# A change to a kernel

A Trainium2 kernel in raw Bass. Each change is traced through the code before it is run; then its result is given, and at the end why.

## The inputs

From the reference program:

~~~python
D_MODEL = 1024
BATCH = 1
SEQ = 1024
DEPTH = 1
DEC_BATCH = 1
DEC_SEQ = 64
PAST_LEN = 1024
CHUNK = 64
NORM_EPS = 1e-6
LOG_FLOOR = 1e-30
HG_HEADS = 4
HG_DK = 128
HG_DV = 128
HG_KW = HG_HEADS * HG_DK
HG_W = HG_HEADS * HG_DV
GLA_HEADS = 4
GLA_DK = 64
GLA_DV = 128
GLA_KW = GLA_HEADS * GLA_DK
GLA_W = GLA_HEADS * GLA_DV
GLA_GATE_RANK = 16
GLA_GATE_NORM = 16.0
IN_SPLITS = (HG_KW, HG_KW, HG_W, HG_W, GLA_KW, GLA_KW, GLA_W, GLA_W, GLA_GATE_RANK, D_MODEL, D_MODEL)
IN_COLS = sum(IN_SPLITS)
N_GROUPS = 4
EXPERTS_PER_GROUP = 8
N_EXPERTS = N_GROUPS * EXPERTS_PER_GROUP
TOPK_IN_GROUP = 2
D_EXPERT = 512
MOE_BLOCK = 128
kernel_name = 'hybrid_hgrn2_gla_hmoe_stream_step'
_drawn_inputs = setup_inputs
def setup_inputs(seed: int = 0) -> dict:
    key = jax.random.key(seed)
    ks = jax.random.split(key, 32)
    f32 = jnp.float32
    def nrm(k, shape, scale):
        return jax.random.normal(k, shape, f32) * scale
    D = D_MODEL
    return {
        'x_prompt': nrm(ks[0], (BATCH, SEQ, D), 1.0),
        'x_sample': nrm(ks[1], (DEC_BATCH, DEC_SEQ, D), 1.0),
        'c_prompt': nrm(ks[2], (BATCH, D), 1.0),
        'c_sample': nrm(ks[3], (DEC_BATCH, D), 1.0),
        'state_hgrn': nrm(ks[4], (DEPTH, DEC_BATCH, HG_HEADS, HG_DK, HG_DV), 0.5),
        'state_gla': nrm(ks[5], (DEPTH, DEC_BATCH, GLA_HEADS, GLA_DK, GLA_DV), 2.0),
        'w_ada': nrm(ks[6], (DEPTH, D, 6 * D), 0.5 * D ** -0.5),
        'b_ada': nrm(ks[7], (DEPTH, 6 * D), 0.02),
        'norm_mix': 1.0 + nrm(ks[8], (DEPTH, D), 0.02),
        'norm_ffn': 1.0 + nrm(ks[9], (DEPTH, D), 0.02),
        'w_in': nrm(ks[10], (DEPTH, D, IN_COLS), D ** -0.5),
        'hg_lb': nrm(ks[11], (DEPTH, HG_KW), 0.5),
        'hg_onorm': 1.0 + nrm(ks[12], (DEPTH, HG_DV), 0.02),
        'w_gk2': nrm(ks[13], (DEPTH, GLA_GATE_RANK, GLA_KW), GLA_GATE_RANK ** -0.5),
        'b_gk': nrm(ks[14], (DEPTH, GLA_KW), 0.1),
        'gla_onorm': 1.0 + nrm(ks[15], (DEPTH, GLA_DV), 0.02),
        'w_br_a': nrm(ks[16], (DEPTH, HG_W, D), HG_W ** -0.5),
        'w_br_b': nrm(ks[17], (DEPTH, GLA_W, D), GLA_W ** -0.5),
        'w_out': nrm(ks[18], (DEPTH, D, D), D ** -0.5),
        'w_rg': nrm(ks[19], (DEPTH, D, N_GROUPS), D ** -0.5),
        'b_rg': nrm(ks[20], (DEPTH, N_GROUPS), 0.01),
        'w_re': nrm(ks[21], (DEPTH, D, N_EXPERTS), D ** -0.5),
        'b_re': nrm(ks[22], (DEPTH, N_EXPERTS), 0.01),
        'w_e_gate': nrm(ks[23], (DEPTH, N_EXPERTS, D, D_EXPERT), D ** -0.5),
        'w_e_up': nrm(ks[24], (DEPTH, N_EXPERTS, D, D_EXPERT), D ** -0.5),
        'w_e_down': nrm(ks[25], (DEPTH, N_EXPERTS, D_EXPERT, D), D_EXPERT ** -0.5),
        'norm_final': 1.0 + nrm(ks[26], (D,), 0.02),
    }
def setup_inputs(seed=0):
    import zlib
    import numpy as np
    out = dict(_drawn_inputs(seed))
    spreads = {}
    factors = {'state_hgrn': 8.0,
     'norm_ffn': 5.388,
     'hg_onorm': 8.0,
     'gla_onorm': 8.0,
     'b_rg': 8.0,
     'b_re': 8.0,
     'norm_final': 2.776}
    for name, (base, spread) in spreads.items():
        noise = np.random.default_rng([zlib.crc32(name.encode()), seed]).standard_normal(out[name].shape)
        drawn = base * np.exp(spread * noise) if base else spread * noise
        out[name] = __import__('jax').numpy.asarray(drawn.astype(out[name].dtype))
    for name, factor in factors.items():
        out[name] = (out[name] * factor).astype(out[name].dtype)
    return out
~~~

## The kernel

This version passes the check below. Parts that the changes do not touch are left out, as marked.

~~~python
from contextlib import ExitStack
from dataclasses import dataclass
from typing import Callable
import numpy as np
import concourse.bass as bass
from concourse import mybir
F32 = mybir.dt.float32
F32R = mybir.dt.float32r
BF16 = mybir.dt.bfloat16
I32 = mybir.dt.int32
U32 = mybir.dt.uint32
ALU = mybir.AluOpType
ACT = mybir.ActivationFunctionType
AX = mybir.AxisListType
P = 128
D = 1024
# ... lines 17 to 19 left out
T = T_PROMPT + T_SAMPLE
NT = T_PROMPT // P
TILES = [(i * P, P) for i in range(NT)] + [(T_PROMPT, T_SAMPLE)]
COLS = [(0, 364), (364, 364), (728, 360)]
DV = 128
# ... lines 25 to 32 left out
NL = len(HALVES)
# ... lines 34 to 61 left out
    def sem(self, name):
        s = self.nc.alloc_semaphore(f"{self.name}_{name}")
        self.sems.append(s)
        return s
# ... lines 66 to 101 left out
def condition(nc, a, s, h, h_hi, h_lo, ident, eps, spaces):
# ... lines 103 to 111 left out
    x = [s.over(f"rows{t}", "t1", 4096 * t, [P, D]) for t in range(NT)] + [s.over("rows_last", "lr", 0, [P, D])]
# ... lines 113 to 118 left out
    hf = [s.over(f"hf_{name}{i}", name, 2 * T * i, [P, T // 2]) for name in ("ke", "qe", "v1") for i in range(2)]
    c_cols, stat, scale, shift = spaces["c_cols"], spaces["stat"], spaces["scale"], spaces["shift"]
    norm_cols = spaces["norm_cols"]
    p_x = [spaces[x][:, :, :].rearrange("p a (k n) -> p (a k) n", n=P) for x in ("p_sc", "p_o")]
    p_small, p_turn = spaces["p_tok"][:, 0:P], spaces["p_tok"][:, 2 * P:].rearrange("p (j n) -> p j n", n=P)
    p_ada = [spaces["p_tok"][:, P:2 * P], spaces["p_u"][:, 0:P]]
# ... lines 125 to 138 left out
    def rows_of(t):
        t0, n = TILES[t]
        return (a["x_prompt"][0, t0:t0 + n, :] if t < NT else a["x_sample"][0]), n
# ... lines 142 to 196 left out
    def keep_turned_act(act, t):
        t0, n = TILES[t]
        act.wait_ge(x_turned, t + 1)
        nc.scalar.activation(xT[:, 0:KD // 2, t0:t0 + n], p_x[t % 2][:, 0:KD // 2, 0:n], ACT.Copy).then_inc(turned_act, 1)
# ... lines 201 to 233 left out
    def affine(act, part, blocks=(0, HK)):
# ... lines 235 to 237 left out
        for i in range(part * HK + blocks[0], part * HK + blocks[1]):
# ... lines 239 to 241 left out
            for t0, n, g in THIRDS[c]:
                m = nc.scalar.activation(hf[i % NHF][:, t0 - COLS[c][0]:t0 - COLS[c][0] + n], xT[:, k, t0:t0 + n], ACT.Identity,
# ... lines 244 to 246 left out
        V = nc.vector
# ... lines 248 to 250 left out
        V.scalar_tensor_tensor(out=q[3], in0=q[0], scalar=EPS, in1=q[2], op0=ALU.add, op1=ALU.mult).then_inc(rstd_dve, 1)
        dve.wait_ge(rstd_dve, 3 * i + 1)
        V.scalar_tensor_tensor(out=q[4], in0=q[3], scalar=-0.5, in1=q[2], op0=ALU.mult, op1=ALU.mult).then_inc(rstd_dve, 1)
        dve.wait_ge(rstd_dve, 3 * i + 2)
        V.scalar_tensor_tensor(out=q[5], in0=q[4], scalar=1.5, in1=q[2], op0=ALU.add, op1=ALU.mult).then_inc(rstd_dve, 1)
# ... lines 256 to 261 left out
    def keep_turned_dve(dve, t):
        t0, n = TILES[t]
        dve.wait_ge(x_turned, t + 1)
        nc.vector.tensor_copy(xT[:, KD // 2:KD, t0:t0 + n], p_x[t % 2][:, KD // 2:KD, 0:n]).then_inc(turned_dve, 1)
    def keep_ada(dve, j):
# ... lines 267 to 269 left out
        for r in range(4):
            rr = slice(32 * r, 32 * r + 2)
            m = nc.vector.tensor_tensor(mod[rr, j, :], p_ada[place[j] % 2][rr, :], mod[rr, j, :], ALU.add)
        m.then_inc(ada_kept, 1)
    def set_affine(dve, half):
        dve.wait_ge(mod_turned, half + 1)
        ks = slice(half * (KD // 2), (half + 1) * (KD // 2))
# ... lines 277 to 282 left out
        V = nc.vector
        dve.wait_ge(c_act, 3)
        V.scalar_tensor_tensor(out=c_tmp[:, :], in0=small[0:2 * KD, :], scalar=0.0, in1=c_tmp[:, :],
                               op0=ALU.min, op1=ALU.subtract).then_inc(c_dve, 1)
# ... lines 287 to 373 left out
def mixers(nc, a, h, h_hi, h_lo, m_hi, m_lo, merged, ident, mod_d, mix_d, gate_d, outs, consts, ahead):
    UNITS = [("gla", 0), ("gla", 1), ("hg", 0), ("hg", 1), ("hg", 2), ("hg", 3)]
    NU, NC = len(UNITS), len(COLS)
    SUB = [2 if kind == "gla" else 1 for kind, _ in UNITS]
# ... lines 378 to 383 left out
    N_HG = [total([int(x) for x in HG], u) for u in range(NU + 1)]
    J0, X0, H0, G0 = ([total(per, u) for u in range(NU + 1)] for per in (NS, [NT * n for n in SUB], SUB, NX))
    N_GLA = [u - N_HG[u] for u in range(NU + 1)]
# ... lines 387 to 399 left out
    def filling(u):
        groups = []
        if u + 1 < NU:
# ... lines 403 to 405 left out
    def filled(u, j):
        groups = filling(u)
        if u + 1 == NU:
# ... lines 409 to 412 left out
    for u_ in range(NU):
# ... lines 414 to 418 left out
        of = u if name[0] == "x" else u + 1
        return next(j for j in range(NS[u]) if ((of, name), NC - 1) in filled(u, j))
    masks, eps = consts["masks"], consts["eps"]
    with Stage(nc, "x") as s:
# ... lines 423 to 429 left out
        tok = s.sb("tok", [P, 2, 3, P])
        diag, sc = s.sb("diag", [P, 2, NL, 64]), s.sb("sc", [P, 2, P])
        state = s.sb("state", [P, 4, DV])
# ... lines 433 to 437 left out
        q, b, ke, qe = s.sb("q", [P, T]), s.sb("b", [P, T]), s.sb("ke", [P, T]), s.sb("qe", [P, T])
        v, g = [v0, s.sb("v1", [P, T])], [g0, s.sb("g1", [P, T])]
        lev = s.sb("lev", [P, NL, T])
        s.sb("rest", [P, 64])
        late_mod = s.sb("late_mod", [P, KD, P])
        spaces = {"c_cols": s.sb("c_cols", [P, KD, 2]), "scale": s.sb("scale", [P, KD, 2]), "shift": s.sb("shift", [P, KD, 2]),
                  "stat": s.sb("stat", [P, 6, NT + 1]), "norm_cols": s.sb("norm_cols", [P, KD])}
        late = [s.over(f"late_{name}", name, 0, [P, 2, 512]) for name in ("v1", "g1", "lr")]
        land = h.over("land", "lo", 0, [P, KD, T])
        gates = [(v[1], g[1])] + [(t1, tg) if i % 2 else (x[0], x[1]) for i in range(1, KD)]
        p_proj, p_sc = s.psum("proj", [P, 2, 512]), s.psum("sc", [P, 2, 512])
        p_tok, p_o, p_u = s.psum("tok", [P, 512]), s.psum("o", [P, 2, 512]), s.psum("u", [P, 512])
        lr_in, lr_split, lr_done, lr_kept = s.sem("lr_in"), s.sem("lr_split"), s.sem("lr_done"), s.sem("lr_kept")
        w_in = [s.sem(f"w_in{i}") for i in range(2)]
        w_hi_done, w_lo_done = s.sem("w_hi_done"), s.sem("w_lo_done")
        proj_done, proj_kept = s.sem("proj_done"), s.sem("proj_kept")
        z_act, z_dve, k_exp, b_done = s.sem("z_act"), s.sem("z_dve"), s.sem("k_exp"), s.sem("b_done")
        q_act, q_dve = s.sem("q_act"), s.sem("q_dve")
        lev_diff, lev_exp, lev_half, lev_ready = s.sem("lev_diff"), s.sem("lev_exp"), s.sem("lev_half"), s.sem("lev_ready")
        ke_diff, ke_exp, eb_done, ends_ready = s.sem("ke_diff"), s.sem("ke_exp"), s.sem("eb_done"), s.sem("ends_ready")
        g_act, g_dve, x_act, x_dve = s.sem("g_act"), s.sem("g_dve"), s.sem("x_act"), s.sem("x_dve")
        gate_out = [s.sem(f"gate_out{i}") for i in range(2)]
        tok_turned, tok_kept, sc_zero = s.sem("tok_turned"), s.sem("tok_kept"), s.sem("sc_zero")
        sc_done, sc_masked, sc_ready, cross_ready = s.sem("sc_done"), s.sem("sc_masked"), s.sem("sc_ready"), s.sem("cross_ready")
        o_done, o_kept, u_done, state_ready = s.sem("o_done"), s.sem("o_kept"), s.sem("u_done"), s.sem("state_ready")
        state_zero, state_in, state_out = s.sem("state_zero"), s.sem("state_in"), s.sem("state_out")
        o_sq, ms_done, rstd_ln, rstd_done = s.sem("o_sq"), s.sem("ms_done"), s.sem("rstd_ln"), s.sem("rstd_done")
        o_scaled, o_ready, o_out = s.sem("o_scaled"), s.sem("o_ready"), [s.sem(f"o_out{i}") for i in range(2)]
        land_in, mix_hi_done, mix_lo_done = [s.sem(f"land_in{i}") for i in range(2)], s.sem("mix_hi_done"), s.sem("mix_lo_done")
        last_exp, last_scaled, last_ready, last_hi, last_lo = (
            s.sem("last_exp"), s.sem("last_scaled"), s.sem("last_ready"), s.sem("last_hi"), s.sem("last_lo"))
        gate_in = [s.sem(f"gate_in{i}") for i in range(2)]
        a_done, b_done_m, a_gated, b_gated, piece_done = (
            s.sem("a_done"), s.sem("b_done_m"), s.sem("a_gated"), s.sem("b_gated"), s.sem("piece_done"))
# ... lines 472 to 478 stand in the diff
        c_cols = spaces["c_cols"]
        block = s.block()
        w_ada = a["w_ada"].rearrange("l (k p) c -> p (l k) c", p=P)
        late_bias_rows = a["b_ada"].rearrange("l (j r c) -> l j r c", r=4, c=P)
        mod_rows = mod_d.rearrange("g (j r c) -> g j r c", r=4, c=P)
        LATE_FIRST, LATE_CHUNKS = 2 * D // 512, {3: (0, 3), 4: (3, 6), 5: (6, 8)}
        late_at = {}
        for u_, (ja, jb) in LATE_CHUNKS.items():
            points = [(u_, name, c) for name in middle(u_)[:3] for c in range(NC)]
            for i_, p in enumerate(range(4 * ja, 4 * jb)):
                late_at.setdefault(points[len(points) * i_ // (4 * (jb - ja))], []).append(p)
        w_cols = a["w_in"].rearrange("l (k p) c -> p (l k) c", p=P)
        w_branch = [a[name].rearrange("l (k p) c -> p (l k) c", p=P) for name in ("w_br_a", "w_br_b")]
        w_out = a["w_out"].rearrange("l (k p) c -> p (l k) c", p=P)
        NB, LAST, MIX_ROWS = KD // 2, HG_HEADS - 1, [4, 5, 6, 7, 0, 1, 2]
        bank_a, bank_b = [p_sc[:, 0], p_sc[:, 1], p_o[:, 1]], [p_proj[:, 0], p_proj[:, 1], p_o[:, 0]]
        starts = {kind: a[name].rearrange("l b h k v -> (l b h k) v") for kind, name in (("hg", "state_hgrn"), ("gla", "state_gla"))}
        def kept(u, name):
            return (place[(u, name), NC - 1] + 1)
        def out_landed(u, sub):
            return 16 * (sum(1 for n in SUB[:u] if n > sub))
        @block.sync
        def _(sp):
            cond.loads(sp)
            col = column(*loads[0])
            sp.dma_start(w[:, 0], w_cols[:, :, col:col + P]).then_inc(w_in[0], 16)
            cond.last_rows(sp)
            cond.more_loads(sp)
            sp.dma_start(lr_w[:, :, :], w_cols[:, :, LR:LR + RANK]).then_inc(lr_in, 16)
            for part in range(2):
                sp.dma_start(gk2[part * RANK:(part + 1) * RANK, :], a["w_gk2"][0]).then_inc(lr_in, 16)
            sp.dma_start(b_gk[:, :], a["b_gk"].rearrange("l (u p) -> p (l u)", p=P), allow_slow_non_contiguous=True).then_inc(lr_in, 16)
            for n, (u, name) in list(enumerate(loads))[1:]:
# ... lines 512 to 515 left out
                if n == 1:
                    sp.dma_start(consts["shapes"], a["shapes"][:, 0:NMASK + P + 4 * (NT + 1)]).then_inc(consts_in, 16)
                    sp.dma_start(consts["onorm_hg"], a["hg_onorm"].rearrange("l v -> v l")).then_inc(consts_in, 16)
                    sp.dma_start(consts["onorm_gla"], a["gla_onorm"].rearrange("l v -> v l")).then_inc(consts_in, 16)
                    for r in range(4):
                        sp.dma_start(late_mod[32 * r:32 * r + 2], late_bias_rows[:, LATE_FIRST:, r, :].partition_broadcast(2)).then_inc(late_bias, 16)
                for p in [p for c in range(NC) for p in late_at.get((*loads[n - 1], c), ())] if n else ():
                    if p == 0:
                        sp.wait_ge(o_out[1], out_landed(NU, 1))
# ... lines 525 to 539 left out
            sp.wait_ge(gate_out[0], 16 * (G0[NU] // 2))
            sp.wait_ge(gate_out[1], 16 * (G0[NU] // 2 - 1))
            sp.wait_ge(late_done, 4 * LATE_CHUNKS[NU - 1][1])
# ... lines 543 to 547 left out
            sp.wait_ge(o_out[0], out_landed(NU - 1, 0))
# ... lines 549 to 552 left out
            sp.wait_ge(x_dve, G0[NU])
            gate_rows(1)
            sp.wait_ge(gate_out[1], 16 * (G0[NU] // 2))
            gate_rows(2)
            for i in range(3, KD):
# ... lines 558 to 560 left out
                if i == 3:
                    sp.wait_ge(o_kept, J0[NU])
                    sp.wait_ge(state_ready, NU * (NT + 1))
                    sp.wait_ge(state_out, 16 * (2 * NU))
# ... lines 565 to 602 left out
        def _(pe):
# ... lines 604 to 631 left out
            def turn(u, i):
                t0, n = TILES[i]
                reach(pe, tok_kept, u * (NT + 1) + i)
                nc.tensor.transpose(p_tok[0:n, 0:P], ke[:, t0:t0 + n], ident[:, :])
                for sub in range(SUB[u]):
                    m = nc.tensor.transpose(p_tok[0:n, (1 + sub) * P:(2 + sub) * P], v[sub][:, t0:t0 + n], ident[:, :])
                m.then_inc(tok_turned, 1)
            def scores(u, j):
                i, sub = divmod(j, SUB[u])
                t0, n = TILES[i]
                ch = slice(sub * (P // SUB[u]), (sub + 1) * (P // SUB[u]))
                reach(pe, sc_masked, J0[u] + j - 1)
                reach(pe, cross_ready, X0[u] + min(j, NT * SUB[u]) - 1)
                for l in range(NL):
                    for h0 in range(0, n, 64):
                        tt = slice(t0 + h0, t0 + h0 + 64)
                        left, right = (k[u % 2], q) if l == 0 else (lev[:, l], lev[:, l])
                        m = nc.tensor.matmul(p_sc[h0:h0 + 64, j % 2, l * 64:(l + 1) * 64], left[ch, tt], right[ch, tt],
                                             start=True, stop=True)
                if n == P:
                    m = nc.tensor.matmul(p_sc[0:64, j % 2, NL * 64:NL * 64 + 64], lev[ch, 0, t0:t0 + 64],
                                         lev[ch, 0, t0 + 64:t0 + P], start=True, stop=True)
                m.then_inc(sc_done, 1)
            def outputs(u, j):
                i, sub = divmod(j, SUB[u])
                t0, n = TILES[i]
                ch = slice(sub * (P // SUB[u]), (sub + 1) * (P // SUB[u]))
                po = p_o[:, j % 2, 0:n]
                vt = tok[:, i % 2, 1 + sub, :]
                if sub == 0:
                    reach(pe, tok_kept, u * (NT + 1) + i + 1)
                    if i == 0:
                        reach(pe, state_zero, u + 1)
                    if i == NT:
                        reach(pe, state_in, 16 * (u + 1))
                    reach(pe, state_ready, u * (NT + 1) + i)
# ... lines 668 to 675 stand in the diff
                reach(pe, o_sq, H0[u] + sub + 1)
                reach(pe, rstd_ln, (H0[u] + sub) * NC + c)
                nc.tensor.matmul(p_tok[:, 0:n], mean[:, :], t1[:, c0:c0 + n], start=True, stop=True).then_inc(ms_done, 1)
            def last_square(c):
                c0, n = COLS[c]
                u = NU - 1
                pe.wait_ge(o_sq, H0[u] + 1)
                if c == 1:
                    pe.wait_ge(state_ready, NU * (NT + 1))
                if c == 2:
                    pe.wait_ge(rstd_ln, H0[u] * NC + 1)
                nc.tensor.matmul((p_u if c == 1 else p_tok)[:, 0:n], mean[:, :], t1[:, c0:c0 + n], start=True, stop=True).then_inc(ms_done, 1)
            def branch_product(i, row, c, out, start, stop):
                c0, n = COLS[c]
                slot = (len(loads) + i) % 2
                return split_matmul(nc, out[:, 0:n], (w_hi[:, slot, row, :], w_lo[:, slot, row, :]),
                                    (h_hi[:, row, c0:c0 + n], h_lo[:, row, c0:c0 + n]), start, stop)
            def branch_b(i, c):
                pe.wait_ge(w_lo_done, len(loads) + i + 1)
                if i:
                    pe.wait_ge(b_gated, (i - 1) * NC + c + 1)
                elif c < 2:
                    pe.wait_ge(proj_kept, len(order))
                else:
                    pe.wait_ge(o_kept, J0[NU])
                for row in range(NB, KD):
                    if i == 0 and c == 0:
                        pe.wait_ge(mix_lo_done, row - NB + 1)
                    m = branch_product(i, row, c, bank_b[c], row == NB, row == KD - 1)
                m.then_inc(b_done_m, 1)
            def branch_a(i, c, rows):
                if i:
                    pe.wait_ge(a_gated, (i - 1) * NC + c + 1)
                elif c < 2:
                    pe.wait_ge(sc_masked, J0[NU])
                    pe.wait_ge(cross_ready, X0[NU])
                for row in rows:
# ... lines 713 to 729 left out
            def low_rank(half, c):
                c0, n = COLS[c]
                out = p_sc[0:2 * RANK, 1, 0:n] if c == 0 else p_o[0:2 * RANK, c - 1, 0:n]
# ... lines 733 to 764 left out
            for u in range(NU):
# ... lines 766 to 783 left out
                for j in range(NS[u]):
# ... lines 785 to 790 left out
                    if u + 1 == NU and j + 1 == NS[u]:
# ... lines 792 to 808 left out
        def _(act):
            nc.scalar.preload_act_table_set("natural_log_exp_and_others")
            def keep(u, name, c):
# ... lines 812 to 828 left out
                elif name == "q" and not HG[u]:
                    nc.scalar.activation(dst[:, c0:c0 + n], bank[:, 0:n], ACT.Copy, scale=float(GLA_DK) ** -0.5).then_inc(proj_kept, 1)
                else:
                    nc.scalar.activation(dst[:, c0:c0 + n], bank[:, 0:n], ACT.Copy).then_inc(proj_kept, 1)
# ... lines 833 to 855 left out
            def query(u):
                act.wait_ge(proj_kept, kept(u, "q"))
                log_one_plus(q, qe, q_act, 4 * N_HG[u])
            def query_exp(u):
                reach(act, q_dve, 2 * N_HG[u] + 1)
                nc.scalar.activation(qe[:, :], qe[:, :], ACT.Exp).then_inc(q_act, 1)
# ... lines 862 to 865 left out
            def ends(u):
# ... lines 867 to 870 left out
                nc.scalar.activation(qe[:, :], b[:, :], ACT.Exp).then_inc(eb_done, 1)
# ... lines 872 to 876 left out
            def gate_x_part(u, n_, part):
                xi = G0[u] + n_
                if part == 0:
                    temp_free(u, n_, 0 if n_ < AX_[u] else SUB[u])
                    act.wait_ge(proj_kept, kept(u, f"x{n_}"))
                log_one_plus_part(part, x[xi % 2], tg, x_act, 4 * xi)
            def gate_x(u, n_):
                for part in range(3):
                    gate_x_part(u, n_, part)
            def gate_x_out(u, n_):
                xi = G0[u] + n_
                kind, i = UNITS[u]
                reach(act, x_dve, xi + 1)
                nc.scalar.activation(x[xi % 2][:, :], x[xi % 2][:, :], ACT.Exp).then_inc(x_act, 1)
                reach(act, x_act, 4 * xi + 4)
                act.dma_start(gate_d[2 * i + n_ if HG[u] else KD + 4 * i + n_], x[xi % 2][:, :]).then_inc(gate_out[xi % 2], 16)
            def gate_g_part(u, sub, part):
                if part == 0:
                    temp_free(u, AX_[u], sub)
                    act.wait_ge(proj_kept, kept(u, f"g{sub}"))
                log_one_plus_part(part, g[sub], tg, g_act, 4 * (H0[u] + sub))
            def gate_g(u, sub):
                for part in range(3):
                    gate_g_part(u, sub, part)
            def gate_g_exp(u, sub):
                reach(act, g_dve, 2 * (H0[u] + sub) + 1)
                nc.scalar.activation(tg[:, :], tg[:, :], ACT.Exp).then_inc(g_act, 1)
            def keep_output(u, j):
                i, sub = divmod(j, SUB[u])
                t0, n = TILES[i]
                reach(act, o_done, J0[u] + j + 1)
                nc.scalar.activation(v[sub][:, t0:t0 + n], p_o[:, j % 2, 0:n], ACT.Copy).then_inc(o_kept, 1)
            def keep_tok(u, i):
# ... lines 910 to 915 stand in the diff
                reach(act, o_kept, J0[u + 1])
                reach(act, b_done, (NT + 1) * min(u + 2, NU))
                reach(act, o_scaled, H0[u] + sub)
                nc.scalar.activation(t1[:, :], v[sub][:, :], ACT.Square).then_inc(o_sq, 1)
            def rstd_part(u, sub, c):
                c0, n = COLS[c]
                reach(act, ms_done, (H0[u] + sub) * NC + c + 1)
                nc.scalar.activation(t1[:, c0:c0 + n], p_tok[:, 0:n], ACT.Ln, bias=eps[:, :]).then_inc(rstd_ln, 1)
            def rstd(u, sub):
                reach(act, rstd_ln, (H0[u] + sub + 1) * NC)
                nc.scalar.activation(t1[:, :], t1[:, :], ACT.Exp, scale=-0.5).then_inc(rstd_done, 1)
            def output_out(u, sub):
                kind, i = UNITS[u]
                reach(act, o_ready, H0[u] + sub + 1)
                act.dma_start(mix_d[i if HG[u] else HG_HEADS + 2 * i + sub], v[sub][:, :]).then_inc(o_out[sub], 16)
            def states_out(u):
                kind, i = UNITS[u]
                prompt, sample = outs[kind]
                for dst, slot, last in ((prompt, 0, NT), (sample, 3, NT + 1)):
                    reach(act, state_ready, u * (NT + 1) + last)
                    act.dma_start(dst[i * P:(i + 1) * P, :], state[:, slot, :]).then_inc(state_out, 16)
            cond.normalise(act)
            keep(0, "k", 0)
            keep(0, "k", 1)
            for c, (c0, n) in enumerate(COLS):
                reach(act, lr_done, c + 1)
                low = p_sc[0:2 * RANK, 1, 0:n] if c == 0 else p_o[0:2 * RANK, c - 1, 0:n]
                nc.scalar.activation(lr[:, c0:c0 + n], low, ACT.Copy).then_inc(lr_kept, 1)
                if c == 0:
                    keep(0, "k", 2)
            act.wait_ge(lr_in, 64)
            for c in range(NC):
                keep(0, "logit", c)
            for part in range(3):
                decay_part(0, part)
            for u in range(NU):
# ... lines 952 to 1047 left out
                act.dma_start(state[:, 2, :], starts[kind][i * P:(i + 1) * P, :]).then_inc(state_in, 16)
                keep_tok(u, 0)
                for j in range(NS[u]):
# ... lines 1051 to 1060 left out
                    if u + 1 == NU and 6 <= j < 9:
                        gate_x_part(u, NX[u] - 1, j - 6)
                    if u + 1 < NU and 0 <= j - filled_by(u, first(u + 1)[0]) < 3:
# ... lines 1064 to 1070 left out
            u = NU - 1
            square(u, 0)
            for c, (c0, n) in enumerate(COLS):
                act.wait_ge(ms_done, H0[u] * NC + c + 1)
                nc.scalar.activation(t1[:, c0:c0 + n], (p_u if c == 1 else p_tok)[:, 0:n], ACT.Ln, bias=eps[:, :]).then_inc(rstd_ln, 1)
                act.wait_ge(rstd_ln, H0[u] * NC + c + 1)
                nc.scalar.activation(t1[:, c0:c0 + n], t1[:, c0:c0 + n], ACT.Exp, scale=-0.5).then_inc(last_exp, 1)
            for c, (c0, n) in enumerate(COLS):
                act.wait_ge(last_ready, c + 1)
                nc.scalar.activation(h_hi[:, LAST, c0:c0 + n], v[0][:, c0:c0 + n], ACT.Copy).then_inc(last_hi, 1)
            gate_x_out(u, NX[u] - 1)
            states_out(u)
            for i in range(KD):
                for c, (c0, n) in enumerate(COLS):
                    if i + 1 == KD:
                        act.wait_ge(piece_done, i * NC + c + 1)
                        nc.scalar.activation(m_hi[:, i, c0:c0 + n], merged[:, i, c0:c0 + n], ACT.Copy).then_inc(m_hi_done, 1)
                if i + 1 < KD:
                    act.wait_ge(piece_done, (i + 1) * NC)
                    nc.scalar.activation(m_hi[:, i, :], merged[:, i, :], ACT.Copy).then_inc(m_hi_done, 1)
            reach(act, state_out, 16 * (2 * NU))
        @block.vector
        def _(dve):
# ... lines 1094 to 1106 left out
            def decay_sum(u):
                reach(dve, z_dve, 3 * u + 3)
                for t0, n in TILES:
                    V.tensor_tensor_scan(b[:, t0:t0 + n], ones[:, 0:n], t1[:, t0:t0 + n], 0.0, ALU.mult, ALU.add).then_inc(b_done, 1)
# ... lines 1111 to 1125 left out
            def query_low(u):
                reach(dve, q_act, 4 * N_HG[u] + 3)
                V.scalar_tensor_tensor(out=qe[:, :], in0=q[:, :], scalar=0.0, in1=qe[:, :],
                                       op0=ALU.min, op1=ALU.subtract).then_inc(q_dve, 1)
            def query_scale(u):
                reach(dve, q_act, 4 * N_HG[u] + 4)
                V.scalar_tensor_tensor(out=q[:, :], in0=q[:, :], scalar=float(HG_DK) ** -0.5, in1=qe[:, :],
# ... lines 1133 to 1142 left out
                V.tensor_tensor(ll[:, :, 1, :], ll[:, :, 1, :], qq[:, :, 1, :], ALU.mult).then_inc(lev_ready, 1)
            def ends(u):
                reach(dve, ke_exp, u + 1)
                V.tensor_tensor(ke[:, :], ke[:, :], k[u % 2][:, :], ALU.mult).then_inc(ends_ready, 1)
                reach(dve, eb_done, 3 * u + 3)
                V.tensor_tensor(qe[:, :], qe[:, :], q[:, :], ALU.mult).then_inc(ends_ready, 1)
            def gate_x(u, n_):
                xi = G0[u] + n_
                reach(dve, x_act, 4 * xi + 3)
                V.scalar_tensor_tensor(out=x[xi % 2][:, :], in0=x[xi % 2][:, :], scalar=0.0, in1=tg[:, :],
                                       op0=ALU.min, op1=ALU.subtract).then_inc(x_dve, 1)
            def gate_g(u, sub):
                reach(dve, g_act, 4 * (H0[u] + sub) + 3)
                V.scalar_tensor_tensor(out=tg[:, :], in0=g[sub][:, :], scalar=0.0, in1=tg[:, :],
                                       op0=ALU.min, op1=ALU.subtract).then_inc(g_dve, 1)
            def gate_g_scale(u, sub):
                reach(dve, g_act, 4 * (H0[u] + sub) + 4)
                V.tensor_tensor(g[sub][:, :], g[sub][:, :], tg[:, :], ALU.mult).then_inc(g_dve, 1)
            def output(u, sub):
                onorm = consts["onorm_hg" if HG[u] else "onorm_gla"]
                reach(dve, rstd_done, H0[u] + sub + 1)
                V.tensor_tensor(v[sub][:, :], v[sub][:, :], t1[:, :], ALU.mult).then_inc(o_scaled, 1)
                reach(dve, o_scaled, H0[u] + sub + 1)
                reach(dve, g_dve, 2 * (H0[u] + sub) + 2)
                V.scalar_tensor_tensor(out=v[sub][:, :], in0=v[sub][:, :], scalar=onorm[:, 0:1], in1=g[sub][:, :],
                                       op0=ALU.mult, op1=ALU.mult).then_inc(o_ready, 1)
            def mask(u, j):
                i, sub = divmod(j, SUB[u])
                n = TILES[i][1]
                reach(dve, sc_done, J0[u] + j + 1)
                V.tensor_tensor(diag[0:n, j % 2], p_sc[0:n, j % 2, 0:NL * 64].rearrange("p (l t) -> p l t", t=64),
                                masks[0:n], ALU.mult).then_inc(sc_masked, 1)
                reach(dve, sc_masked, J0[u] + j + 1)
# ... lines 1176 to 1181 stand in the diff
                red.then_inc(sc_ready, 1)
            def advance(u, j):
                i, sub = divmod(j, SUB[u])
                if sub != SUB[u] - 1:
                    return
                of, to = (i % 2, (i + 1) % 2) if i < NT else (2, 3)
                reach(dve, u_done, J0[u] + j + 1)
                reach(dve, state_ready, u * (NT + 1) + i)
                if i == NT:
                    reach(dve, state_in, 16 * (u + 1))
                V.scalar_tensor_tensor(out=state[:, to, :], in0=state[:, of, :], scalar=eb_last[:, u % 2, i:i + 1],
                                       in1=p_u[:, 0:DV], op0=ALU.mult, op1=ALU.add).then_inc(state_ready, 1)
            low_no = 0
            def next_low():
                nonlocal low_no
                n = low_no
                if n == len(loads) + KD:
                    return
                reach(dve, w_hi_done, n + 1)
                V.tensor_tensor(w_lo[:, n % 2], w[:, n % 2], w_hi[:, n % 2].bitcast(F32), ALU.subtract).then_inc(w_lo_done, 1)
                low_no += 1
            def mix_low(n):
                row = MIX_ROWS[n]
                dve.wait_ge(mix_hi_done, n + 1)
                V.tensor_tensor(h_lo[:, row, :], land[:, row, :], h_hi[:, row, :].bitcast(F32), ALU.subtract).then_inc(mix_lo_done, 1)
            def last_output(c):
                c0, n = COLS[c]
                u = NU - 1
                part = v[0][:, c0:c0 + n]
                dve.wait_ge(last_exp, c + 1)
                dve.wait_ge(o_kept, J0[NU])
                V.tensor_tensor(part, part, t1[:, c0:c0 + n], ALU.mult).then_inc(last_scaled, 1)
                dve.wait_ge(last_scaled, c + 1)
# ... lines 1215 to 1237 left out
            def keep_late(u):
# ... lines 1239 to 1241 left out
                for j in range(ja, jb):
                    at = (1 + j - ja) * P
                    for r in range(4):
                        rr = slice(32 * r, 32 * r + 2)
# ... lines 1246 to 1248 left out
            next_low()
            cond.full_rows(dve)
            dve.wait_ge(squares, NT + 1)
            next_low()
            dve.wait_ge(filled_in, 2)
            dve.wait_ge(consts_in, 48)
            V.memset(sc[:, :, :], 0.0).then_inc(sc_zero, 1)
# ... lines 1256 to 1259 left out
            for u in range(NU):
# ... lines 1261 to 1264 left out
                for l in range(NL):
                    level_diff(u, l)
                    if l == 2:
                        next_low()
# ... lines 1269 to 1276 left out
                if not HG[u]:
                    next_low()
                if HG[u]:
                    query_low(u)
                    query_scale(u)
                    next_low()
                else:
                    dve.wait_ge(proj_kept, kept(u, "q"))
                level_queries(u, 0)
                level_queries(u, 1)
                if u:
                    output(u - 1, 0)
                level_queries(u, 2)
                level_queries(u, 3)
                if u:
                    gate_x(u - 1, NX[u - 1] - 1)
                for l in range(4, NL):
                    level_queries(u, l)
                if HG[u]:
                    next_low()
                    ends(u)
                    gate_x(u, 0)
                else:
                    gate_x(u, 0)
                    next_low()
                    ends(u)
                if two:
                    output(u - 1, 1)
                if not HG[u]:
                    next_low()
                    gate_x(u, 1)
                    next_low()
                    next_low()
                    next_low()
                    gate_g(u, 0)
                    gate_g_scale(u, 0)
                else:
# ... lines 1314 to 1319 stand in the diff
                for j in range(NS[u]):
                    if j + 1 < NS[u]:
                        mask(u, j + 1)
                    advance(u, j)
                    for (of, name), c in filled(u, j - 1) if j else []:
                        if c == 0 and name != "logit":
                            next_low()
                    if j == 3:
                        gate_g(u, SUB[u] - 1)
                    if j == 5:
                        gate_g_scale(u, SUB[u] - 1)
                    if u + 1 < NU:
                        if j == filled_by(u, first(u + 1)[0]) + 3:
                            decay_log(u + 1)
                        if j == filled_by(u, first(u + 1)[0]) + 4:
                            decay_bound(u + 1)
                    if not HG[u] and j == filled_by(u, "x2") + 3:
                        gate_x(u, 2)
                    if u + 1 == NU and NB <= j < 2 * NB:
                        mix_low(j - NB)
                if u + 1 < NU:
                    decay_sum(u + 1)
            for n in range(NB, len(MIX_ROWS)):
                mix_low(n)
            last_output(0)
            last_output(1)
            last_low(0)
# ... lines 1347 to 1352 stand in the diff
                for c in range(NC):
                    gate_b(i, c)
                if i:
                    merged_low(i - 1, 0, T)
                for c in range(NC):
                    gate_a(i, c)
                    if c == 0:
                        next_low()
                    if i + 1 == KD and c:
                        merged_low(i, *COLS[c - 1])
            merged_low(KD - 1, *COLS[NC - 1])
def rstd_newton(V, eng, q, done, n0):
    V.tensor_scalar(q[:, 3:4], q[:, 0:1], EPS, q[:, 2:3], ALU.add, ALU.mult).then_inc(done, 1)
    reach(eng, done, n0 + 1)
    V.tensor_scalar(q[:, 4:5], q[:, 3:4], q[:, 2:3], -0.5, ALU.mult, ALU.mult).then_inc(done, 1)
    reach(eng, done, n0 + 2)
    V.tensor_scalar(q[:, 5:6], q[:, 4:5], 1.5, q[:, 2:3], ALU.add, ALU.mult).then_inc(done, 1)
    reach(eng, done, n0 + 3)
def out_router(nc, a, mod_d, x2_d, h2_d, m_hi, m_lo, ident, consts, route, early, ahead):
    NTT = NT + 1
    eid, pos, wts, m_all = route["eid"], route["pos"], route["wts"], route["m_all"]
    with Stage(nc, "o") as s:
        w = ahead["w"]
        w_hi, w_lo = s.sb("w_hi", [P, KD, D], F32R), s.sb("w_lo", [P, KD, D], F32R)
        rows = s.sb("rows", [P, 2, 3, D])
        x, x2, h2 = s.sb("x", [P, 2, D]), s.sb("x2", [P, 2, D]), s.sb("h2", [P, 2, D])
        hT = s.sb("hT", [P, KD, P])
        stat = s.sb("stat", [P, 2, 8])
        w_r, b_r = s.sb("w_r", [P, KD, 36]), s.sb("b_r", [P, 36])
        m_tile, m_before = s.sb("m_tile", [P, NTT, NE], BF16), s.sb("m_before", [P, NE], BF16)
        tri_b, ones_b = s.sb("tri_b", [P, P], BF16), s.sb("ones_b", [P, P], BF16)
        p_m, p_h = s.psum("m", [P, 2, D]), s.psum("h", [P, KD, P])
        at, digits = s.sb("at", [P, 2, 2, P], BF16), s.sb("digits", [P, 2, 2, 2, NE], BF16)
# ... lines 1386 to 1415 left out
        def x_rows(t):
            t0, n = TILES[t]
            return (a["x_prompt"][0, t0:t0 + n, :] if t < NT else a["x_sample"][0]), n
        @block.sync
        def _(sp):
            sp.dma_start(h2[:, 0, 0:P], a["shapes"][:, NMASK + P + 4 * (NT + 1):]).then_inc(tri_in, 16)
            ROW_ORDER, PARTS = [(g, i) for g in range(2) for i in range(3)], (2, 4, 3)
            def mod_rows(g, i):
                sp.dma_start(rows[:, g, i, :], mod_d[g:g + 1, PARTS[i] * D:(PARTS[i] + 1) * D].partition_broadcast(P)).then_inc(rows_in, 16)
# ... lines 1425 to 1436 left out
            def store(t):
                t0, n = TILES[t]
                reach(sp, x2_ready, t + 1)
                sp.dma_start(x2_d[t0:t0 + n, :], x2[0:n, t % 2, :]).then_inc(x2_out[t % 2], 16)
                reach(sp, h2_ready, t + 1)
                sp.dma_start(h2_d[t0:t0 + n, :], h2[0:n, t % 2, :]).then_inc(h2_out[t % 2], 16)
# ... lines 1443 to 1471 left out
        def _(act):
            for k in range(KD):
                reach(act, w_in[k % 4], 16 * (k // 4 + 1))
                nc.scalar.activation(w_hi[:, k, :], w[:, k % 4, :], ACT.Copy).then_inc(w_hi_done, 1)
# ... lines 1476 to 1491 left out
            def keep_turned(t):
# ... lines 1493 to 1496 left out
                nc.scalar.activation(hT[:, :, 0:n], p_h[:, :, 0:n], ACT.Copy).then_inc(hT_ready, 1)
# ... lines 1498 to 1510 left out
        def _(dve):
# ... lines 1512 to 1518 left out
            def residual(t):
# ... lines 1520 to 1523 left out
                V.tensor_tensor(x2[0:n, t % 2, :], p_m[0:n, t % 2, :], rows[0:n, g, 0, :], ALU.mult).then_inc(m_gated, 1)
# ... lines 1525 to 1527 left out
            def norm(t):
# ... lines 1529 to 1532 left out
                V.scalar_tensor_tensor(out=h2[0:n, t % 2, :], in0=x2[0:n, t % 2, :], scalar=q[:, 5:6], in1=rows[0:n, g, 1, :],
                                       op0=ALU.mult, op1=ALU.mult).then_inc(h2_scaled, 1)
                reach(dve, h2_scaled, t + 1)
                V.tensor_tensor(h2[0:n, t % 2, :], h2[0:n, t % 2, :], rows[0:n, g, 2, :], ALU.add).then_inc(h2_ready, 1)
# ... lines 1537 to 1540 left out
            def choose(b):
# ... lines 1542 to 1551 left out
                step(V.tensor_reduce(of(gmax), of(lg)[:, :, 0:4], AX.X, ALU.max))
# ... lines 1553 to 1555 left out
                V.tensor_reduce(of(group), of(cand_g), AX.X, ALU.min).then_inc(gap_ready, 1)
# ... lines 1557 to 1560 left out
                step(V.tensor_reduce(of(sel), of(picked).rearrange("p t g e -> p t e g"), AX.X, ALU.add))
                step(V.tensor_reduce(of(best), of(sel), AX.X, ALU.max))
# ... lines 1563 to 1565 left out
                step(V.tensor_reduce(of(first), of(cand), AX.X, ALU.min))
                step(V.tensor_tensor(of(one_e), of(cand), each(first, 8), ALU.is_equal))
                step(V.scalar_tensor_tensor(out=of(below), in0=of(one_e), scalar=-3e38, in1=of(below), op0=ALU.mult, op1=ALU.add))
                V.tensor_reduce(of(second), of(below), AX.X, ALU.max).then_inc(diff_ready, 1)
# ... lines 1570 to 1572 left out
                step(V.tensor_reduce(of(best), of(cand), AX.X, ALU.min))
# ... lines 1574 to 1579 left out
            def weigh(b):
# ... lines 1581 to 1583 left out
                step(V.tensor_reduce(gsum[:, ta:tb], gap[:, ta:tb], AX.X, ALU.add))
# ... lines 1585 to 1592 left out
                step(V.tensor_reduce(pos[:, ta:tb, :], ranked[:, ta:tb], AX.X, ALU.add))
            def count_tiles(out, tb):
                step(V.tensor_reduce(counted, m_tile[:, 0:tb, :].rearrange("p t e -> p e t"), AX.X, ALU.add))
# ... lines 1596 to 1615 left out
            for g in range(2):
                V.scalar_tensor_tensor(out=rows[:, g, 1, :], in0=rows[:, g, 1, :], scalar=1.0, in1=x2[:, 0, :],
# ... lines 1618 to 1651 left out
        def _(pe):
            def project(t, half):
                t0, n = TILES[t]
# ... lines 1655 to 1657 left out
                for k in range(KD):
                    m = split_matmul(nc, p_m[0:n, t % 2, c:c + 512], (m_hi[:, k, t0:t0 + n], m_lo[:, k, t0:t0 + n]),
# ... lines 1660 to 1742 left out
def half_rows(part, half):
    n = KD // 2 if part != "d" else F // P // 2
    return slice(half * n, (half + 1) * n)
# ... lines 1746 to 1750 left out
def experts(nc, a, mod_d, x2_d, outs, consts, route, table_d, h2_d, y_d, ident, early):
# ... lines 1752 to 1754 left out
    with Stage(nc, "e") as s:
# ... lines 1756 to 1777 left out
        before, owner = s.sb("before", [1, NOVER, NE]), s.sb("owner", [1, NOVER])
# ... lines 1779 to 1815 left out
        diag, diag_last = s.over("diag", "xg", 0, [P, NT, 2, P]), s.sb("diag_last", [P, 2, P])
        sums, diag_ready = [p_x[:, :, :].rearrange("p k n -> p (k n)"), p_y[:, :]], s.sem("diag_ready")
# ... lines 1818 to 1826 left out
        def diagonal(t):
            return diag[:, t] if t < NT else diag_last
# ... lines 1829 to 1835 left out
        def _(sp):
# ... lines 1837 to 1865 left out
            for t in range(NTT):
                t0, n = TILES[t]
                sp.dma_start(ys[0:n, t], y_rows[t0:t0 + n]).then_inc(y_in[t], 16)
            for t in range(NTT):
                t0, n = TILES[t]
                dst = outs[0][0, t0:t0 + n, :] if t < NT else outs[1][0]
# ... lines 1872 to 1956 left out
        def _(act):
            nc.scalar.preload_act_table_set("natural_log_exp_and_others")
            def high(part, e, halves=(0, 1)):
                for half in halves:
# ... lines 1961 to 1964 left out
                    nc.scalar.activation(his[part][:, half_rows(part, half), :], staged(part, e, half), ACT.Copy).then_inc(hi_done[part], 1)
            def x_high(e):
                reach(act, x_turned, e + 1)
                nc.scalar.activation(x_hi[:, :, :], p_x[:, :, :], ACT.Copy).then_inc(x_hi_done, 1)
# ... lines 1969 to 1979 left out
            def hidden_high(e):
                reach(act, h_turned, e + 1)
                nc.scalar.activation(hid_hi[:, :, :], p_h[:, :, :], ACT.Copy).then_inc(h_hi_done, 1)
            def keep_y(e):
# ... lines 1984 to 1986 left out
                nc.scalar.activation(y[:, e % 2, :], p_y[0:N, :], ACT.Copy).then_inc(y_kept, 1)
# ... lines 1988 to 2002 left out
            with act.If(n > 0):
                with act.Fori(0, n) as e:
                    act.wait_ge(v_turned, after(e + 1))
                    act.wait_ge(v_u_done, after(e))
                    nc.scalar.activation(v_xT[:, :, :], p_x[:, :, :], ACT.Copy).then_inc(v_xT_ready, 1)
# ... lines 2008 to 2018 left out
                    nc.scalar.activation(v_y[:, :], p_y[0:N, :], ACT.Copy).then_inc(v_y_kept, 1)
            def scale_y(t):
                n = TILES[t][1]
                act.wait_ge(y_in[t], 16)
                nc.scalar.activation(y1[0:n, t % 3, :], ys[0:n, t, 0, :], ACT.Copy, scale=wts[0:n, t, 0:1]).then_inc(y_scaled, 1)
# ... lines 2024 to 2045 left out
        def _(dve):
# ... lines 2047 to 2069 left out
            step(V.tensor_reduce(first[:, :], hot[:, :, :], AX.X, ALU.add))
# ... lines 2071 to 2080 left out
            step(V.tensor_reduce(owner[:, :], before[:, :, :], AX.X, ALU.add))
# ... lines 2082 to 2084 left out
            def low(part, e, halves=(0, 1)):
                for half in halves:
                    rows = half_rows(part, half)
                    reach(dve, hi_done[part], 2 * e + half + 1)
                    V.tensor_tensor(los[part][:, rows, :], staged(part, e, half), his[part][:, rows, :].bitcast(F32),
# ... lines 2090 to 2273 left out
def program(nc, a, outs, scratch):
    with Stage(nc, "all") as s:
# ... lines 2276 to 2294 left out
        with Stage(nc, "h") as h:
            h_hi = h.sb("hi", [P, KD, T], F32R)
            h_lo = h.sb("lo", [P, KD, T], F32R)
            rows = {kind: tuple(x.rearrange("l b h k v -> (l b h k) v") for x in o)
                    for kind, o in (("hg", (outs[2], outs[4])), ("gla", (outs[3], outs[5])))}
            mixers(nc, a, h, h_hi, h_lo, m_hi, m_lo, merged, ident, scratch["mod"], scratch["mix"], scratch["gate"], rows, consts,
                   ahead)
        with Stage(nc, "mg") as m:
# ... lines 2303 to 2312 left out
            rest = m.over("rows", "lo", 0, [P, 4, D])
# ... lines 2314 to 2334 left out
~~~

## The check

Each version is built for the chip and then run in the instruction-level simulator with its race detector on. The run must end, and the outputs must be finite and agree with the reference within bounds. A version can fail by a data race, a semaphore race, a deadlock, NaN or inf, wrong values, a read of memory that it has not written, or a refusal by the build. The simulator fills memory that was never written with NaN and refuses most reads of bytes that still belong to an earlier tile. The race detector takes semaphore waits and drains, with what follows from them, as order. Queue order serves between TensorE's matmuls and transposes, except in the row-tile case below; on another engine it does not order a compute instruction's write after an earlier compute instruction's read, whatever the distance. It also counts as data races, when nothing orders them, two engines on one PSUM bank and 32-partition quadrant, reads included; two matmuls from different row tiles of one tiling mode into one bank and quadrant; and two Pool instructions in which different Q7 cores both read or both write the same 16 partitions, the cores being counted from each operand's start partition. A wait on an engine's compute instruction covers its earlier compute instructions. Most reads of SBUF or PSUM bytes last written under another tensor's name are refused, padding included.

## Change 1, to the kernel above

~~~diff
--- before.py
+++ after.py
@@ -472,7 +472,7 @@
         m_hi_done, m_lo_done = s.sem("m_hi_done"), s.sem("m_lo_done")
         late_in, late_bias, late_done, late_kept, late_out = (
             [s.sem(f"late_in{i}") for i in range(3)], s.sem("late_bias"), s.sem("late_done"), s.sem("late_kept"), s.sem("late_out"))
-        consts_in = s.sem("consts_in")
+        consts_in, top_zero = s.sem("consts_in"), s.sem("top_zero")
         spaces.update(p_o=p_o, p_sc=p_sc, p_tok=p_tok, p_u=p_u)
         cond = condition(nc, a, s, h, h_hi, h_lo, ident, eps, spaces)
         turned_act, turned_dve, chan_low, squares = cond.sems
@@ -668,8 +668,16 @@
                 reach(pe, o_kept, J0[u] + j - 1)
                 reach(pe, sc_ready, J0[u] + j + 1)
                 reach(pe, cross_ready, X0[u] + min(j + 1, NT * SUB[u]))
-                nc.tensor.matmul(po, state[ch, i % 2 if i < NT else 2, :], qe[ch, t0:t0 + n], start=True, stop=False)
-                nc.tensor.matmul(po, vt[:, :], sc[:, j % 2, 0:n], start=False, stop=True).then_inc(o_done, 1)
+                if u == NU - 1 and n == P:
+                    if i == 0:
+                        pe.wait_ge(top_zero, 1)
+                    nc.tensor.matmul(po, vt[0:64, :], sc[0:64, j % 2, :], start=True, stop=False)
+                    nc.tensor.matmul(po, state[ch, i % 2, :], qe[ch, t0:t0 + n], start=False, stop=False)
+                    nc.tensor.matmul(p_o[:, j % 2, 64:P], tok[:, i % 2, 2, :], sc[:, j % 2, 0:64], start=False, stop=True).then_inc(o_done, 1)
+                else:
+                    rows = slice(0, n if u == NU - 1 else P)
+                    nc.tensor.matmul(po, state[ch, i % 2 if i < NT else 2, :], qe[ch, t0:t0 + n], start=True, stop=False)
+                    nc.tensor.matmul(po, vt[rows, :], sc[rows, j % 2, 0:n], start=False, stop=True).then_inc(o_done, 1)
                 nc.tensor.matmul(p_u[ch, 0:DV], tok[0:n, i % 2, 0, ch], vt[0:n, :], start=True, stop=True).then_inc(u_done, 1)
             def mean_square(u, sub, c):
                 c0, n = COLS[c]
@@ -910,6 +918,8 @@
                 t0, n = TILES[i]
                 reach(act, tok_turned, u * (NT + 1) + i + 1)
                 reach(act, u_done, J0[u] + (i - 1) * SUB[u])
+                if u == NU - 1 and n == P:
+                    nc.scalar.activation(tok[64:P, i % 2, 2, :], p_tok[64:P, P:2 * P], ACT.Copy)
                 nc.scalar.activation(tok[0:n, i % 2, 0:1 + SUB[u], :], p_tok[0:n, 0:(1 + SUB[u]) * P].rearrange("p (a c) -> p a c", c=P),
                                      ACT.Copy).then_inc(tok_kept, 1)
             def square(u, sub):
@@ -1176,6 +1186,9 @@
                 reach(dve, o_done, J0[u] + j - 1)
                 if n == P:
                     V.tensor_copy(sc[0:64, j % 2, 64:P], p_sc[0:64, j % 2, NL * 64:NL * 64 + 64]).then_inc(cross_ready, 1)
+                if u == NU - 1:
+                    V.tensor_reduce(sc[0:n, j % 2, 0:64], diag[0:n, j % 2].rearrange("p l t -> p t l"), AX.X, ALU.add).then_inc(sc_ready, 1)
+                    return
                 for h0 in range(0, n, 64):
                     red = V.tensor_reduce(sc[h0:h0 + 64, j % 2, h0:h0 + 64], diag[h0:h0 + 64, j % 2].rearrange("p l t -> p t l"),
                                           AX.X, ALU.add)
@@ -1314,6 +1327,8 @@
                     next_low()
                 reach(dve, state_out, 16 * (2 * u))
                 V.memset(state[:, 0, :], 0.0).then_inc(state_zero, 1)
+                if u == NU - 1:
+                    V.memset(tok[0:64, :, 2, :], 0.0).then_inc(top_zero, 1)
                 if u in LATE_CHUNKS:
                     keep_late(u)
                 mask(u, 0)
@@ -1347,6 +1362,7 @@
             last_output(2)
             last_low(1)
             last_low(2)
+            next_low()
             gate_x(NU - 1, NX[NU - 1] - 1)
             for i in range(KD):
                 dve.wait_ge(gate_in[i % 2], 32 * (i // 2 + 1))
~~~

### Trace

1. The hunks in order.
 - Semaphore `top_zero` is added beside `consts_in`.
 - PE `outputs`: for the last unit (u=5, "hg" 3, SUB 1) and full tiles, three matmuls replace two, into `p_o[:, j % 2]`, and they read `tok[.., 2, :]`. The other branch gains a `rows` slice.
 - ACT `keep_tok`: for u=5 and n=128, an extra copy of `p_tok[64:P, P:2P]` into `tok[64:P, i % 2, 2, :]`.
 - DVE `mask`: for u=5, one reduce into `sc[0:n, j % 2, 0:64]`, then return.
 - DVE: for u=5, a memset of `tok[0:64, :, 2, :]`, which increments `top_zero`.
 - DVE tail: one extra `next_low()` before the last `gate_x`.

2. Arithmetic of a full tile, u=5, j=i=0. Scores are laid out [s, t] in 64-blocks. The reduce puts block 0 (s 0–63, t 0–63) in `sc[0:64, 0, 0:64]` and block 1 (s 64–127, t 64–127) in `sc[64:128, 0, 0:64]`. The cross block (s 0–63, t 64–127) is copied to `sc[0:64, 0, 64:128]`. Matmul 1 takes v rows 0–63 against `sc[0:64, 0, :]`, all 128 columns. Matmul 2 adds the state term. Matmul 3 adds `tok[:, 0, 2, :]` against `sc[:, 0, 0:64]` into columns 64–127, where tok's top half is zero and its bottom half is v rows 64–127. The sum equals the old one. `sc[64:128, .., 64:128]` is stale but no longer read.

3. Written bits: matmul 1 has `start=True` over 128 partitions and 128 columns, so every bit of the used range is set. Matmuls 2 and 3 then add, by the Trainium skill's PSUM page. Columns 0–63 get no `stop=True`. That page says `last_mm` behaves as 0x0, so on the chip the ACT read after `o_done` is sound.

4. Row tiles: matmul 1 has K=64 starting at partition 0, the others K=128. Do two row tiles of one mode meet in a bank? Only one K=64 tile, at row 0, writes p_o in this unit. The sample tile's `vt[0:64]` product starts at row 0 too. No pair of different row tiles of one mode arises in this unit.

5. Sample tile, j=8, n=64: the else branch has `rows = slice(0, 64)`, so the leftover block in `sc[64:128, 0, 0:64]`, once zero, is not multiplied. For u<5, `rows` is 0:128, and `sc` keeps its old layout because the old reduce loop still runs. The last unit has no later unit that would need the zeros.

6. tok column 2: who holds it before? Units 0 and 1 (gla) write it in `keep_tok` and PE reads it as sub 1. Has the memset an order after those? DVE ran `advance` for every tile of units 0 and 1, waiting `u_done` at J0[u]+j+1. PE issues that matmul after the reads and after waiting `tok_kept`. Closed. For u≥2, `keep_tok` writes column 2 only in partitions 64–127, by the new copy, so the zeros stay.

7. The new ACT copy, i=0, 1, 4, 7. It follows `reach(act, tok_turned, ...)`, so p_tok is complete. For i≥2, its slot i%2 was last read by matmul 3 of tile i−2. `reach(act, u_done, J0[u] + (i - 1) * SUB[u])` asks for i−1 tiles of this unit, that is tiles 0..i−2, and the u matmul follows matmul 3. Tile 4 asks for 3, covering tile 2. The copy carries no increment, but the following activation increments `tok_kept`, which covers it. PE waits `tok_kept` at u*(NT+1)+i+1 before reading, and the next `turn` waits on it before p_tok is overwritten. Partitions 64–127 to 64–127, PSUM to SBUF, are legal on ACT. The memset covers partitions 0–63, disjoint from the copy.

8. `top_zero`: one increment of 1, one wait for 1 at i=0 on PE. The memset precedes `mask(5, 0)` on DVE, whose `sc_ready` PE already needs, so the wait adds no cycle. Later tiles inherit it from PE order.

9. `mask` on DVE: `sc` slot j%2 is rewritten at j after `reach(dve, o_done, J0[u] + j - 1)`, which covers tile j−2. At j=0 the previous user of slot 0 is unit 4's j=8, while that wait asks only J0[5]−1. `advance(4, 8)` waited `u_done` J0[5], later on PE than the read, so it closes. `diag` slot j%2 is written before the o_done wait. `advance(u, j-2)` ran earlier and waited u_done for tile j−2, whose outputs needed `sc_ready` j−2, so the reduce has finished. `sc_ready` still rises by one per tile, and covers the cross copy.

10. The extra `next_low()`. It is guarded by `if n == len(loads) + KD: return`, so the count stays bounded. Before the tail, the low part of branch 0 must already exist: `gate_b(0, c)` precedes the loop's first call, and `branch_b(0)` waits `w_lo_done` len(loads)+1. So at least len(loads)+1 lows are done, and the new call takes at most one step of lead, probably branch 1. The slot it overwrites last served the final projection, finished well before. `w_lo` is protected by the same `w_hi_done` wait that guards `w_hi`.

11. Can it hang? It waits `w_hi_done` for branch 1 before `gate_x(NU-1, ...)`. The sync queue waits `x_dve` G0[NU] before `gate_rows(1)`, and that value comes from this very `gate_x`. If branch 1's weights were loaded behind that wait, a cycle would close. The branch weight loads and the writer of `w_hi` lie in left-out lines. The printed ACT tail contains neither, and the raw slot is free as soon as the last projection's low is taken, so an early load is possible. Nothing printed puts it behind the wait.

12. Inside the loop: at i the call after `gate_a(i, 0)` now takes branch i+2, whose slot needs branch i finished on PE. With i=1, `branch_a(1, 2)` waits `a_gated` 3, given by i=0, and `branch_b(1, c)` waits `b_gated` c+1, also from i=0. So PE finishes branch 1 without DVE's remaining gates. With i=0, `branch_a(0, c)` waits on no gate at all. From i=6 the guard returns. Only a weight load queued behind gate rows that wait on `gate_a(i, 2)` could block this, again in unprinted lines.

13. Weighing: the attention rewrite closes on values, bits and order. The riskiest new access is the ACT write of tok column 2, closed by `reach(act, u_done, J0[u] + (i - 1) * SUB[u])`. The remaining doubt is a hang from the earlier low step, which rests on unprinted lines. A pass is forecast, with deadlock as the alternative.

Verdict before the run: it passes the check (chance of passing: 70 in 100).

### Result

The version passed the check. It also gave the right result on a Trainium2 chip.

## Why change 1 passed

A near version failed with a data race:

~~~text
PsumBankConflict: PSUM bank conflict (core 0): PE WRITE(x_psum_o) and the earlier PE WRITE(x_psum_o) both use PSUM bank 5, partitions 0-31, and nothing orders them: the earlier instruction is PE instruction #4877 and engine PE is only synchronized with PE instructions through #4835. PSUM collision: two Tensor Engine matmuls from different row tiles (stationary operands at SBUF partitions 0 and 64, tiling mode 64x128) write the same PSUM bank quadrant (partitions 0-127 and 0-127) without ordering. The PE array runs different row tiles of one tiling mode concurrently; on trn2 this is NRT error 1004 (PSUM_COLLISION) at 4 or more fp32 columns per matmul and silently wrong sums at 1-2 columns.
[cut]
~~~

From that version to this one:

~~~diff
--- before.py
+++ after.py
@@ -473,5 +473,5 @@
         late_in, late_bias, late_done, late_kept, late_out = (
             [s.sem(f"late_in{i}") for i in range(3)], s.sem("late_bias"), s.sem("late_done"), s.sem("late_kept"), s.sem("late_out"))
-        consts_in = s.sem("consts_in")
+        consts_in, top_zero = s.sem("consts_in"), s.sem("top_zero")
         spaces.update(p_o=p_o, p_sc=p_sc, p_tok=p_tok, p_u=p_u)
         cond = condition(nc, a, s, h, h_hi, h_lo, ident, eps, spaces)
@@ -670,10 +670,13 @@
                 reach(pe, cross_ready, X0[u] + min(j + 1, NT * SUB[u]))
                 if u == NU - 1 and n == P:
+                    if i == 0:
+                        pe.wait_ge(top_zero, 1)
                     nc.tensor.matmul(po, vt[0:64, :], sc[0:64, j % 2, :], start=True, stop=False)
                     nc.tensor.matmul(po, state[ch, i % 2, :], qe[ch, t0:t0 + n], start=False, stop=False)
-                    nc.tensor.matmul(p_o[:, j % 2, 64:P], vt[64:P, :], sc[64:P, j % 2, 0:64], start=False, stop=True).then_inc(o_done, 1)
+                    nc.tensor.matmul(p_o[:, j % 2, 64:P], tok[:, i % 2, 2, :], sc[:, j % 2, 0:64], start=False, stop=True).then_inc(o_done, 1)
                 else:
+                    rows = slice(0, n if u == NU - 1 else P)
                     nc.tensor.matmul(po, state[ch, i % 2 if i < NT else 2, :], qe[ch, t0:t0 + n], start=True, stop=False)
-                    nc.tensor.matmul(po, vt[:, :], sc[:, j % 2, 0:n], start=False, stop=True).then_inc(o_done, 1)
+                    nc.tensor.matmul(po, vt[rows, :], sc[rows, j % 2, 0:n], start=False, stop=True).then_inc(o_done, 1)
                 nc.tensor.matmul(p_u[ch, 0:DV], tok[0:n, i % 2, 0, ch], vt[0:n, :], start=True, stop=True).then_inc(u_done, 1)
             def mean_square(u, sub, c):
@@ -916,4 +919,6 @@
                 reach(act, tok_turned, u * (NT + 1) + i + 1)
                 reach(act, u_done, J0[u] + (i - 1) * SUB[u])
+                if u == NU - 1 and n == P:
+                    nc.scalar.activation(tok[64:P, i % 2, 2, :], p_tok[64:P, P:2 * P], ACT.Copy)
                 nc.scalar.activation(tok[0:n, i % 2, 0:1 + SUB[u], :], p_tok[0:n, 0:(1 + SUB[u]) * P].rearrange("p (a c) -> p a c", c=P),
                                      ACT.Copy).then_inc(tok_kept, 1)
@@ -1323,4 +1328,6 @@
                 reach(dve, state_out, 16 * (2 * u))
                 V.memset(state[:, 0, :], 0.0).then_inc(state_zero, 1)
+                if u == NU - 1:
+                    V.memset(tok[0:64, :, 2, :], 0.0).then_inc(top_zero, 1)
                 if u in LATE_CHUNKS:
                     keep_late(u)
~~~

The weak place is the last unit's output in `outputs`, where one accumulation in `p_o[:, j % 2]` mixes a 64-row product with full-height ones. The first product uses `vt[0:64, :]`, a K=64 row tile at partition 0. The lower half goes in through `tok[:, i % 2, 2, :]`, all 128 partitions, so no K=64 tile at partition 64 writes that bank in this unit. Its padding is right because `V.memset(tok[0:64, :, 2, :], 0.0)` zeroes the top, `pe.wait_ge(top_zero, 1)` orders it, and the new copy in `keep_tok` fills partitions 64 to 127, covered by `tok_kept`.

The near version used `vt[64:P, :]` with `sc[64:P, j % 2, 0:64]`. Its message names two writes to `x_psum_o` with stationary operands at partitions 0 and 64, mode 64x128. The pair is likely that tile's first and third products; the full-height state product between them orders nothing for the checker. The rule stands in the message and in the Trainium skill's PSUM page: different row tiles of one tiling mode may not write one bank and quadrant at the same time, and TensorE queue order does not help. The kernel before the change used `vt[:, :]`, one full-height product, so the hazard could not arise there.

The trace in hindsight. Step 4 decided it: "Only one K=64 tile, at row 0, writes p_o in this unit", which, for the reported race, is what separates this version from the near one. The `rows` slice of step 5 is a second difference: it keeps the sample tile from multiplying the leftover block in `sc[64:128, 0, 0:64]`. Steps 2, 6, 7 and 8 close the values, the zeroed half and its waits. 

Steps 10 to 12 rested on left-out lines: the weight loads, the writer of `w_hi` and the gates' bodies. Their open doubt, a hang from the extra `next_low()`, is settled by the run, which ended both in the simulator and on the chip; why the loads come early enough remains unprinted.

To carry over. When a matmul is split along the contraction inside one accumulation group, list each piece's start partition and height: two pieces from different row tiles of one tiling mode must not write one PSUM bank and quadrant unordered, and zero-padding one piece to full height avoids it if the padding is written and waited for.
